# Hybrid layer: state-space branch, attention, router and sixteen-expert mixture

A Trainium2 kernel in Tile, and a series of changes to it. Each change is traced through the code, then its result is given.

The kernel runs one layer over 1024 tokens of width 1024 in phases, each with its own pools, while 40 shared `s4` slots carry the 4 KiB tiles across phases. In the fourth phase a loop over eight blocks of 128 tokens forms the output projection on the tensor engine, stores the residual row to `out` and the normalised row to `h2d`, and routes each token to two experts; `place` and `slots` give each token a slot for each of its two experts, and `early_tables` reads the first tile of expert positions 0 and 8 before routing ends. The fifth phase walks the list `tiles`: it gathers rows of `h2d`, runs the expert's matmuls, adds the result to rows gathered from `out` into `og[n % 3]`, and scatters the sums back. Tracked dependencies order the accesses to `out`, except the pairs that `access` declares to touch other rows. A last phase loops over tiles that did not fit the fixed list.

## The inputs

The reference program's inputs, by name, type and shape:

~~~text
x: float32 [1, 1024, 1024]
mix_norm_gain: float32 [1, 1024]
w_in: float32 [1, 1024, 4096]
b_gate: float32 [1, 2048]
q_gain: float32 [1, 64]
k_gain: float32 [1, 64]
rel_bias: float32 [1, 8, 320]
ssm_lambda_re: float32 [1, 32, 64]
ssm_lambda_im: float32 [1, 32, 64]
ssm_log_step: float32 [1, 32]
ssm_b_re: float32 [1, 32, 64, 16]
ssm_b_im: float32 [1, 32, 64, 16]
ssm_c_re: float32 [1, 32, 16, 64]
ssm_c_im: float32 [1, 32, 16, 64]
ssm_d: float32 [1, 512]
w_glu: float32 [1, 512, 512]
b_glu: float32 [1, 512]
w_branch: float32 [1, 1024, 1024]
w_out: float32 [1, 1024, 1024]
ffn_norm_gain: float32 [1, 1024]
w_group_router: float32 [1, 1024, 4]
group_bias: float32 [1, 4]
w_expert_router: float32 [1, 1024, 16]
expert_bias: float32 [1, 16]
w_e_gate: float32 [1, 16, 1024, 256]
w_e_up: float32 [1, 16, 1024, 256]
w_e_down: float32 [1, 16, 256, 1024]
~~~

## The kernel

This version passes the check below. Parts that the changes do not touch are left out, as marked.

~~~python
import math
from collections import deque
from contextlib import ExitStack, nullcontext
import concourse.bass as bass
import concourse.tile as tile
from concourse import mybir
from concourse._compat import with_exitstack
F32 = mybir.dt.float32
F32R = mybir.dt.float32r
BF = mybir.dt.bfloat16
I32 = mybir.dt.int32
U32 = mybir.dt.uint32
AF = mybir.ActivationFunctionType
OP = mybir.AluOpType
AX = mybir.AxisListType
T = 1024
D = 1024
KB = 8
EPS = 1e-6
BIG = 1e30
NS = 40
NX1 = 7
PAIRED = 4
EARLY = 6
LB = 5
XB = 6
AH = 3
PRE = (0, 1, 2, 4)
FB, FQ = 4, 2
LIGHT, HEAVY, TAIL = (1, 1, 1), (0, 0, 1), (2, 2, 2)
SHARED = 5
SH = 2
@with_exitstack
def hybrid_layer(ctx, tc, a, out):
    nc = tc.nc
    act, dve, pe, pool, sp = nc.scalar, nc.vector, nc.tensor, nc.gpsimd, nc.sync
    const = ctx.enter_context(tc.tile_pool(name="const", bufs=1))
    main = ctx.enter_context(tc.tile_pool(name="main", bufs=NS))
    dram = ctx.enter_context(tc.tile_pool(name="dram", bufs=1, space=bass.MemoryType.DRAM))
    def s4(shape, dt, name):
        return main.tile(shape, dt, name=name, tag="s4")
    def f(ap):
        return ap.bitcast(F32)
    bg = deque()
    def pump(n=1):
        for _ in range(n):
            while bg:
                try:
                    next(bg[0])
                    break
                except StopIteration:
                    bg.popleft()
    ident = const.tile([128, 128], F32, name="ident")
    iot = const.tile([128, 128], F32, name="iot")
    pool.iota(iot, pattern=[[1, 128]], base=0, channel_multiplier=-1, allow_small_or_imprecise_dtypes=True)
    dve.tensor_scalar(ident, iot, 0.0, None, op0=OP.is_equal)
    nhalf = const.tile([128, 16], F32, name="nhalf")
    dve.memset(nhalf, -0.5)
    gmix = const.tile([128, KB], F32, name="gmix")
    hb = const.tile([128, 16], F32, name="hb")
    hg = const.tile([128, 4], F32, name="hg")
    qg = const.tile([128, 1], F32, name="qg")
    kg = const.tile([128, 1], F32, name="kg")
    small = const.tile([128, 16], F32, name="small")
    ss = const.tile([128, KB], F32, name="ss")
    rs = const.tile([128, KB], F32, name="rs")
    ph0, ph1 = ExitStack(), ExitStack()
    nrm = ph0.enter_context(tc.tile_pool(name="nrm", reuse_waits="tile", bufs=1))
    prm = ph1.enter_context(tc.tile_pool(name="prm", reuse_waits="tile", bufs=1))
    x1 = ph1.enter_context(tc.tile_pool(name="x1", reuse_waits="tile", bufs=NX1))
    ps = ph1.enter_context(tc.tile_pool(name="ps1", reuse_waits="tile", bufs=1, space=bass.MemoryType.PSUM))
    def pst(tag, bufs, n=512, p=128):
        t = ps.tile([128, 512], F32, name=tag, tag=tag, bufs=bufs)
        return t[:p, :n]
    def e4(shape, dt, name):
        return x1.tile(shape, dt, name=name, tag="e4")
    def unit_load(src, c0, name):
        lo = s4([128, KB, 128], F32, name + "r")
        sp.dma_start(lo, src[:, c0:c0 + 128].rearrange("(k p) c -> p k c", p=128))
        return lo
    def split(raw, name, new=None):
        hi = (new or s4)(list(raw.shape), F32R, name + "h")
        lo = (new or s4)(list(raw.shape), F32R, name + "l")
        act.activation(hi, raw, AF.Copy)
        dve.tensor_sub(lo, raw, f(hi))
        return hi, lo
# ... lines 87 to 99 left out
    def norm_x(b):
        junk = e4([128, D], F32, "junk")
        act.activation(junk, xt[b], AF.Square, accum_out=ss[:, b:b + 1])
        dve.tensor_scalar(small[:, b:b + 1], ss[:, b:b + 1], 1.0 / D, EPS, op0=OP.mult, op1=OP.add)
        pool.tensor_tensor(rs[:, b:b + 1], small[:, b:b + 1], nhalf[:, :1], op=OP.pow)
        dve.tensor_scalar(xt[b], xt[b], rs[:, b:b + 1], None, op0=OP.mult)
    def x_transpose(p, b, kb):
        pe.transpose(p[:, b % 4 * 128:b % 4 * 128 + 128], xt[b][:, kb * 128:(kb + 1) * 128], ident)
    def h_out(p, half, kb):
        c = slice(512 * half, 512 * half + 512)
        act.activation(hh[kb][:, c], p, AF.Copy, scale=gmix[:, kb:kb + 1])
        dve.scalar_tensor_tensor(hl[kb][:, c], p, gmix[:, kb:kb + 1], f(hh[kb])[:, c],
                                 op0=OP.mult, op1=OP.subtract)
    def u_unit(half, m, step):
        wh, wl = uw[m]
        p = pst("mm", 4)
# ... lines 116 to 121 left out
    with tc.manual_schedule():
# ... lines 123 to 136 left out
        def second(kb):
            p = pst(("tr", "inc")[kb // 2 % 2], 2)
            for b in range(4, 8):
                x_transpose(p, b, kb)
            h_out(p, 1, kb)
        u_unit(0, 2, second)
        uw[3] = split(uw_raw[3], "uw")
        P = {}
        for n, w in (("lstep", 16), ("lre", 16), ("lim", 16)):
            P[n] = prm.tile([128, w], F32, name=n)
# ... lines 147 to 149 left out
        for n in ("bre", "bim", "cre", "cim"):
            if n[0] == "c":
                P[n] = prm.tile([128, 16, 16], F32, name=n)
            sp.dma_start(P[n], a[n])
        tmask = prm.tile([128, 128], F32, name="tmask")
        sp.dma_start(tmask, a["tmask"])
        ztail = prm.tile([128, 128], F32, name="ztail")
        dve.memset(ztail, 0.0)
        dsk = prm.tile([32, 16, 16], F32, name="dsk")
# ... lines 159 to 163 left out
        def pt(name, w=16):
            return prm.tile([128, w], F32, name=name)
# ... lines 166 to 172 left out
        MAGIC = 12582912.0
# ... lines 174 to 180 left out
        PI = 3.1415925
# ... lines 182 to 186 left out
        pw = [prm.tile([128, 16, 9], F32, name=n) for n in ("pwr", "pwi")]
# ... lines 188 to 196 left out
        def pc(k0, k1, bc=None):
            v = [q[:, :, k0:k1] for q in pw]
            return [q.to_broadcast([128, 16, bc]) for q in v] if bc else v
# ... lines 200 to 236 left out
        bb = [prm.tile([128, 16, 16], F32, name=n) for n in ("bbr", "bbi")]
# ... lines 238 to 248 left out
        ncim = prm.tile([128, 16, 16], F32, name="ncim")
        dve.tensor_scalar(ncim, P["cim"], -1.0, None, op0=OP.mult)
        dmask = prm.tile([32, 16], F32, name="dmask")
# ... lines 252 to 254 left out
        bbd = prm.tile([128, 2, 4, 32], F32, name="bbd")
        pool.memset(bbd, 0.0)
    ud = [dram.tile([128, 8, 128], F32, name=f"ud{m}") for m in range(4)]
    gd = [dram.tile([16384 + 128], F32, name=f"gd{m}") for m in range(4)]
    for m in range(4):
        sp.dma_start(gd[m][16384:].rearrange("(p c) -> p c", p=1), ztail[:1])
    yd = [dram.tile([128, 8, 128], F32, name=f"yd{m}") for m in range(4)]
    U, TB, Z = {}, {}, {}
    zd = [dram.tile([128, T], F32, name=f"zd{m}") for m in range(4)]
    ET, YT = {}, {}
    def ssm_e(h):
        sl = slice(8 * h, 8 * h + 8)
        E = [s4([128, 8, 128], F32, "E") for _ in range(2)]
# ... lines 268 to 290 left out
    CAW, TW, US = {}, {}, {}
    def ssm_coef(q):
# ... lines 293 to 296 left out
        CA = e4([128, 2, 4, 8, 16], F32, "CA")
# ... lines 298 to 306 left out
        W = e4([128, 2, 4, 16, 8], F32, "W")
# ... lines 308 to 317 left out
    def ssm_wt(q):
        CA, W = CAW[q]
        WT = e4([128, 2, 512], F32, "WT")
# ... lines 321 to 331 left out
    def ssm_taps(q):
        sl = slice(4 * q, 4 * q + 4)
        CA, W = CAW[q]
# ... lines 335 to 345 left out
        G = e4([128, 4, 128], F32, "G")[:32]
# ... lines 347 to 349 left out
    def ssm_u(q):
        Uq = e4([128, 8, 128], F32, "U")
        sp.dma_start(Uq, bass.AP(tensor=ud[q].tensor, offset=ud[q].offset, ap=[[128, 128], [16384, 8], [1, 128]]))
        US[q] = Uq
    def ssm_tt(q):
        Tt = e4([128, 8, 128], F32, "Tt")
        sp.dma_start(Tt, bass.AP(tensor=gd[q].tensor, offset=gd[q].offset, ap=[[16, 128], [2048, 8], [1, 128]]))
        TB[q] = Tt
    def ssm_mask(q):
        for k in range(1, 8):
            c = TB[q][:, :, 16 * k:16 * k + 16]
            act.activation(c, c, AF.Copy, scale=tmask[:, 16 * k:16 * k + 1])
# ... lines 362 to 375 left out
    def ssm():
# ... lines 377 to 392 left out
        for q in range(4):
# ... lines 394 to 422 left out
            S = e4([128, 2, 4, 128], F32, "S")
# ... lines 424 to 440 left out
            Y = e4([128, 8, 128], F32, "Y")
# ... lines 442 to 500 left out
    def split_next():
        if raws:
            s, t = raws.popleft()
            wts[s].append(split(t, "q"))
            more()
# ... lines 506 to 516 left out
    def norm_qk():
        dst, rn = scale.popleft()
        dst = dst.rearrange("p (h d) -> p h d", h=8)
        dve.tensor_mul(dst, dst, rn[:, :, None].to_broadcast([128, 8, 64]))
# ... lines 521 to 546 left out
    for s in range(3):
        W = wts[s]
        if s:
            qk[s - 1] = [s4([128, 2, 512], F32, "qk") for _ in range(4)]
        for half in range(2):
# ... lines 552 to 579 left out
            st = nrm.tile([128, 2, 4, 8], F32, name="st", tag="st", bufs=2)
            for j in range(4):
                dst = qk[s - 1][2 * half + j // 2][:, j % 2]
                sq = nrm.tile([128, 512], F32, name="sq", tag="sq", bufs=2)
# ... lines 584 to 590 left out
    def norm_rest():
        yield
        while scale:
            norm_qk()
            yield
# ... lines 596 to 602 left out
    wk = ph2.enter_context(tc.tile_pool(name="wk", reuse_waits="tile", bufs=1))
    ps = ph2.enter_context(tc.tile_pool(name="ps2", reuse_waits="tile", bufs=1, space=bass.MemoryType.PSUM))
    yah, yal = [], []
    def load_bias(h):
        t = wk.tile([128, 640], F32, name="bias", tag="bias", bufs=4)
        sp.dma_start(t, a["bias"][h])
        btab[h] = t
    gtd = dram.tile([len(PRE), 128, T], F32, name="gtd")
    def gate_load(m):
        t = s4([128, KB, 128], F32, "gr")
        sp.dma_start(t, a["w_in"][:, 2048 + 128 * m:2176 + 128 * m].rearrange("(k p) c -> p k c", p=128))
        return t
    def gates():
        for j, m in enumerate(PRE):
# ... lines 617 to 625 left out
            for half in range(2):
# ... lines 627 to 634 left out
                gt = wk.tile([128, 512], F32, name="gt", tag="gt", bufs=2)
# ... lines 636 to 639 left out
    def fill(n):
        for _ in range(n):
            next(gate, None)
# ... lines 643 to 651 left out
    SM, PT, OV = {}, {}, {}
# ... lines 653 to 655 left out
    def do_qk(n):
        p, i = divmod(n, 8)
        k0 = 128 * max(i - 4, 0)
        S = [ps.tile([128, 2, 512], F32, name=f"S{o}", tag=f"S{o}", bufs=1) for o in range(2)]
# ... lines 660 to 666 left out
    def do_softmax(n):
# ... lines 668 to 670 left out
        S = [t.rearrange("p h c -> p (h c)") for t in SM.pop(n)]
        sm = wk.tile([128, 4], F32, name="sum", tag="sum", bufs=3)
        prs = []
        for o in range(2):
            sb = wk.tile([128, 640], F32, name="sb", tag="sb", bufs=5)
            mx = wk.tile([128, 1], F32, name="mx", tag="mx", bufs=4)
# ... lines 677 to 684 left out
    def do_tr(n):
# ... lines 686 to 688 left out
        pt = wk.tile([128, 1280], F32, name="pt", tag="pt", bufs=2)
# ... lines 690 to 720 left out
    NI = 32
# ... lines 722 to 762 left out
    tp = ph3.enter_context(tc.tile_pool(name="tp", reuse_waits="tile", bufs=1))
    xp = ph3.enter_context(tc.tile_pool(name="xp", reuse_waits="tile", bufs=8))
    ps = ph3.enter_context(tc.tile_pool(name="ps3", reuse_waits="tile", bufs=1, space=bass.MemoryType.PSUM))
    def h512(name):
        return tp.tile([128, 512], F32, name=name, tag=name, bufs=2)
    def x4(shape, dt, name):
        return xp.tile(shape, dt, name=name, tag="x4")
    def half_unit_load(src, r0, c0):
        t = tp.tile([128, 4, 128], F32, name="hur", tag="hur", bufs=2)
        sp.dma_start(t, src[r0:r0 + 512, c0:c0 + 128].rearrange("(k p) c -> p k c", p=128))
        return t
    def half_unit_split(t):
        w = x4([128, 2, 4, 128], F32R, "hu")
        act.activation(w[:, 0], t, AF.Copy)
        dve.tensor_sub(w[:, 1], t, f(w)[:, 0])
        return w[:, 0], w[:, 1]
    def full_unit_load(c0):
        lo = x4([128, KB, 128], F32, "fur")
        sp.dma_start(lo, a["w_in"][:, c0:c0 + 128].rearrange("(k p) c -> p k c", p=128))
        return lo
    def full_unit_split(lo):
        return split(lo, "fu", x4)
# ... lines 785 to 793 left out
    def u_load(u):
        if u[0] == "g":
            return full_unit_load(2048 + 128 * u[1])
        if u[0] == "b":
            return half_unit_load(a["w_branch"], 512 * u[1], 128 * u[2])
        return half_unit_load(a["w_glu"], 0, 128 * u[1])
    def u_split(u, t):
        return full_unit_split(t) if u[0] == "g" else half_unit_split(t)
# ... lines 802 to 807 left out
    def out_load(n):
        for kb in range(len(wor), len(wor) + n):
            wor.append(x4([128, D], F32, "wor"))
            sp.dma_start(wor[kb], a["w_out"][128 * kb:128 * kb + 128])
    def out_split(n):
        for kb in range(len(woh), len(woh) + n):
            woh.append(s4([128, D], F32R, "woh"))
            wol.append(s4([128, D], F32R, "wol"))
            act.activation(woh[kb], wor[kb], AF.Copy)
            (pool if kb % 2 else dve).tensor_tensor(wol[kb], wor[kb], f(woh[kb]), op=OP.subtract)
# ... lines 818 to 878 left out
    RAW = {}
# ... lines 880 to 898 left out
    rt = ph4.enter_context(tc.tile_pool(name="rt", reuse_waits="tile", bufs=1))
    xp = ph4.enter_context(tc.tile_pool(name="xp4", reuse_waits="tile", bufs=7))
    ps = ph4.enter_context(tc.tile_pool(name="ps4", reuse_waits="tile", bufs=1, space=bass.MemoryType.PSUM))
    h2d = dram.tile([T, D], F32, name="h2d")
    def rtile(name, shape, dt=F32, bufs=1):
        return rt.tile(shape, dt, name=name, tag=name, bufs=bufs)
    def byk(t):
        return t.rearrange("p (k q) -> p q k", k=KB)
    def natural(t):
        return t.rearrange("p (q k) -> p q k", k=KB)
# ... lines 909 to 912 left out
    def regroup(eng, dst, src):
        for d0, s0, n in ((0, 0, 12), (12, 20, 4), (16, 12, 8)):
            eng.tensor_copy(dst[..., d0:d0 + n], src[..., s0:s0 + n])
# ... lines 916 to 919 left out
    regroup(pool, rbias, rbias0)
    wr, wr0 = rtile("wr", [128, KB, 24]), x4([128, KB, 24], F32, "wr0")
    sp.dma_start(wr0, a["w_router"])
    regroup(pool, wr, wr0)
    dve.tensor_mul(wr, wr, gT[:, :, None].to_broadcast([128, KB, 24]))
    wrs = rtile("wrs", [128, KB, 48], F32R)
    dve.tensor_copy(wrs[:, :, :24], wr)
    dve.tensor_sub(wrs[:, :, 24:], wr, f(wrs)[:, :, :24])
    i48 = rtile("i48", [128, 24])[:48]
    dve.tensor_add(i48, ident[:48, :24], ident[:48, 24:48])
    i144 = rtile("i144", [128, 144])
    pool.iota(i144, pattern=[[1, 144]], base=0, channel_multiplier=0, allow_small_or_imprecise_dtypes=True)
    thr = rtile("thr", [128, 16])
    dve.memset(thr[:, :8], 191.5)
# ... lines 934 to 937 left out
    i8 = const.tile([128, 8], F32, name="i8")
    pool.tensor_copy(i8, i144[:, :8])
    num = const.tile([128, 16], F32, name="num")
    pool.tensor_copy(num, i144[:, :16])
    pool.tensor_scalar(num[:, 4:8], num[:, 4:8], 8.0, None, op0=OP.add)
    pool.tensor_scalar(num[:, 8:], num[:, 8:], 4.0, None, op0=OP.subtract)
    full = rtile("full", [128, 2])
    dve.tensor_scalar(full, i144[:, 0:16:8], 1152.0, 128.0, op0=OP.mult, op1=OP.add)
    kofs = rtile("kofs", [128, 16])
    pool.tensor_scalar(kofs, i144[:, :16], -9217.0, None, op0=OP.mult)
    eoff = rtile("eoff", [128, 16])
    pool.iota(eoff, pattern=[[1152, 16]], base=0, channel_multiplier=0, allow_small_or_imprecise_dtypes=True)
    dve.tensor_add(thr, thr, eoff)
    tok1 = rtile("tok1", [128, 8])
    pool.iota(tok1, pattern=[[128, 8]], base=1, channel_multiplier=1, allow_small_or_imprecise_dtypes=True)
    tri = rtile("tri", [128, 128], BF)
    dve.tensor_scalar(tri, iot, 0.0, None, op0=OP.is_gt)
    ones = rtile("ones", [128, 128], BF)
    dve.memset(ones, 1.0)
    cum = rtile("cum", [128, 16], BF)
    dve.tensor_scalar(cum, eoff, 1.0 / 128, None, op0=OP.mult)
    slot = ps.tile([128, 432], F32, name="slot", tag="slot", bufs=1)
    sq2, rs2 = rtile("sq2", [128, 16]), rtile("rs2", [128, 8])
    X1, X1T, LG, CH = {}, {}, {}, {}
    def x1_transpose(b, hf):
        if b >= PAIRED and hf == 0:
            X1T[b] = x4([128, KB, 128], F32, "x1T")
        if b < PAIRED and b % 2 == 0:
            X1T[b, hf] = [s4([128, 4, 256], F32R, n) for n in ("x1h", "x1l")]
        p = pst("tr", 2)
        for i in range(4):
            kb = 4 * hf + i
            pe.transpose(p[:, 128 * i:128 * i + 128], X1[b][:, 128 * kb:128 * kb + 128], ident)
        if b >= PAIRED:
            act.activation(X1T[b][:, 4 * hf:4 * hf + 4].rearrange("p k c -> p (k c)"), p, AF.Copy)
            return
        hi, lo = [t[:, :, 128 * (b % 2):128 * (b % 2) + 128] for t in X1T[b - b % 2, hf]]
        p = p.rearrange("p (k c) -> p k c", k=4)
        act.activation(hi, p, AF.Copy)
        dve.tensor_sub(lo, p, f(hi))
    def logits(b, hf):
        if hf == 0:
            LG[b] = pst("lg", 2)
        for kb in range(4 * hf, 4 * hf + 4):
            mm = pe.matmul(LG[b][:, :24], X1T[b][:, kb], wr[:, kb], start=(kb == 0), stop=(kb == 7))
        return mm
    def pair_logits(b, hf):
        if hf == 0:
            LG[b, 0] = pst("lg", 2, n=256, p=48)
        g = LG[b, 0]
        hi, lo = X1T.pop((b, hf))
        for k in range(4):
            w = wrs[:, 4 * hf + k]
            pe.matmul(g, w, hi[:, k], start=(hf + k == 0), stop=False, skip_group_check=True)
            pe.matmul(g[:24], w[:, :24], lo[:, k], start=False, stop=(hf == 1 and k == 3), skip_group_check=True)
        if hf:
            t = LG[b, 1] = rtile("lgT", [128, 256])[:48]
            act.activation(t, LG.pop((b, 0)), AF.Copy)
    def pair_sum(b):
        t = LG.pop((b, 1))
        g = pst("lg", 2)
        for i in range(2):
            pe.matmul(g[:, 64 * i:64 * i + 24], t[:, 128 * i:128 * i + 128], i48, start=True, stop=True)
            LG[b + i] = g[:, 64 * i:64 * i + 64]
    def choose(b):
        X1T.pop(b, None)
        lg = rtile("lg", [128, 24], bufs=2)
        w = rtile("w", [128, 64], bufs=2)
        ix = rtile("ix", [128, 16], U32, bufs=2)
        g8, e8 = w[:, 0:8], w[:, 8:16]
        gi, ei, pen = w[:, 16:17], w[:, 18:20], w[:, 20:24]
        ge, gs, ngm, dm, e2, w1, wk2 = [w[:, c:c + n] for c, n in
                                        ((24, 4), (28, 1), (29, 1), (30, 1), (31, 1), (32, 1), (34, 2))]
        L16 = w[:, 40:56]
        dve.scalar_tensor_tensor(lg, LG[b][:, :24], rs2[:, b:b + 1], rbias, op0=OP.mult, op1=OP.add)
        dve.max(g8, lg[:, :8])
        dve.max_index(ix[:, :8], g8, lg[:, :8])
        dve.tensor_scalar(ngm, g8[:, 0:1], -1.0, None, op0=OP.mult)
        dve.tensor_copy(gi, ix[:, 0:1])
        act.activation(ge, lg[:, :4], AF.Exp, bias=ngm, accum_out=gs)
        dve.tensor_scalar(pen, grp, gi, -BIG, op0=OP.not_equal, op1=OP.mult)
        dve.tensor_add(L16.rearrange("p (g e) -> p g e", e=4), lg[:, 8:].rearrange("p (g e) -> p g e", e=4),
                       pen[:, :, None].to_broadcast([128, 4, 4]))
        dve.max(e8, L16)
        dve.max_index(ix[:, 8:16], e8, L16)
        dve.tensor_sub(dm, e8[:, 1:2], e8[:, 0:1])
        dve.tensor_copy(ei, ix[:, 8:10])
        last = act.activation(e2, dm, AF.Exp)
        OH = rtile("OH", [128, 2, 16], bufs=2)
        dve.tensor_tensor(OH, i144[:, None, :16].to_broadcast([128, 2, 16]),
                          ei[:, :, None].to_broadcast([128, 2, 16]), op=OP.is_equal)
        mk = rtile("mk", [128, 16], BF, bufs=2)
        dve.tensor_add(mk, OH[:, 0], OH[:, 1])
        dve.tensor_scalar(w1, e2, 1.0, gs, op0=OP.add, op1=OP.mult)
        dve.reciprocal(wk2[:, 0:1], w1)
        dve.tensor_mul(wk2[:, 1:2], wk2[:, 0:1], e2)
        wx = rtile("wx", [128, 2, 2], F32R, bufs=2)
        dve.tensor_scalar(wx[:, 0], wk2, 0.5, None, op0=OP.mult)
        dve.scalar_tensor_tensor(wx[:, 1], wk2, 0.5, f(wx)[:, 0], op0=OP.mult, op1=OP.subtract)
        CH[b] = (OH, mk, f(wx))
        return last
    def place(b):
        OH, mk, wx = CH.pop(b)
        LG_ = LG.pop(b)
        r = LG_[:, 32:48]
        pe.matmul(r, tri, mk, start=True, stop=False, skip_group_check=True)
        pe.matmul(r, ones, cum, start=False, stop=True, skip_group_check=True)
        rk = rtile("rk", [128, 32], bufs=2)
        up, rk = rk[:, :16], rk[:, 16:]
        dve.tensor_tensor(up, r, thr, op=OP.is_gt)
        dve.scalar_tensor_tensor(rk, up, 64.0, r, op0=OP.mult, op1=OP.add)
        dve.tensor_add(cum, cum, mk)
        if b == EARLY - 1:
            n2 = LG_[:, 48:50]
            pe.matmul(n2, ones, cum[:, 0:16:8], start=True, stop=True, skip_group_check=True)
            bump = rtile("bump", [128, 2])
            dve.scalar_tensor_tensor(bump[:1], n2[:1], -1.0, full[:1], op0=OP.mult, op1=OP.add)
            dve.scalar_tensor_tensor(cum[:1, 0:16:8], bump[:1], 0.0, cum[:1, 0:16:8], op0=OP.max, op1=OP.add)
        t2 = rtile("t2", [128, 2, 16], bufs=2)
        lin = rtile("lin", [128, 6], bufs=2)
        dve.tensor_mul(t2, OH, rk[:, None, :].to_broadcast([128, 2, 16]))
        dve.tensor_reduce(lin[:, 0:2], t2, AX.X, OP.add)
        dve.tensor_scalar(lin[:, 2:4], lin[:, 0:2], 1.0 / 128, -0.498, op0=OP.mult, op1=OP.add)
        dve.tensor_scalar(lin[:, 2:4], lin[:, 2:4], MAGIC, MAGIC, op0=OP.add, op1=OP.subtract)
        dve.scalar_tensor_tensor(lin[:, 4:6], lin[:, 2:4], -128.0, lin[:, 0:2], op0=OP.mult, op1=OP.add)
        LR = []
        for kx in range(2):
            L = rtile("L", [128, 128], F32R, bufs=4)
            R = rtile("R", [128, 3, 144], F32R, bufs=4)
            (pool if b < 6 else dve).tensor_scalar(L, i144[:, :128], lin[:, 4 + kx:5 + kx], None, op0=OP.is_equal)
            for j, v in enumerate((tok1[:, b:b + 1], wx[:, 0, kx:kx + 1], wx[:, 1, kx:kx + 1])):
                dve.tensor_scalar(R[:, j], i144, lin[:, 2 + kx:3 + kx], v, op0=OP.is_equal, op1=OP.mult)
            LR.append((L, R))
        CH[b] = LR
    def slots(b):
        for kx, (L, R) in enumerate(CH.pop(b)):
            pe.matmul(slot, L, R.rearrange("p a c -> p (a c)"), start=(b == 0 and kx == 0),
                      stop=(b == 7 and kx == 1), skip_group_check=True)
    def norm(b):
        dve.tensor_scalar(small[:, b:b + 1], sq2[:, 2 * b:2 * b + 1], sq2[:, 2 * b + 1:2 * b + 2], 1.0 / D,
                          op0=OP.add, op1=OP.mult)
        dve.tensor_scalar(small[:, b:b + 1], small[:, b:b + 1], EPS, None, op0=OP.add)
        pool.tensor_tensor(rs2[:, b:b + 1], small[:, b:b + 1], nhalf[:, :1], op=OP.pow)
    def h2_store(b):
        h2 = x4([128, D], F32, "h2")
        act.activation(byk(h2), natural(X1[b]), AF.Copy, scale=rs2[:, b:b + 1])
        pool.tensor_tensor(h2, h2, grow, op=OP.mult)
        sp.dma_start(h2d[128 * b:128 * b + 128], h2)
        X1.pop(b)
    ide = const.tile([128, 2], I32, name="ide")
    ghe = const.tile([128, 2], F32, name="ghe")
    def early_tables():
        te, tg = rtile("tee", [128, 2]), rtile("tge", [128, 2])
        v = slot.rearrange("p (x e c) -> p x e c", x=3, c=9)[:, :, 0:16:8, 0]
        dve.tensor_scalar(te, v[:, 0], 0.0, 4096.0, op0=OP.is_equal, op1=OP.mult)
        dve.scalar_tensor_tensor(ide, v[:, 0], -1.0, te, op0=OP.add, op1=OP.add)
        for i in range(2):
            pool.indirect_dma_start(
                out=xg[i], out_offset=None, in_=h2d[:128 * EARLY],
                in_offset=bass.IndirectOffsetOnAxis(ap=ide[:, i:i + 1], axis=0),
                bounds_check=128 * EARLY - 1, oob_is_err=False)
        dve.tensor_copy(tg, v[:, 1])
        dve.tensor_add(ghe, tg, v[:, 2])
    XE, HE_, OG = {}, {}, {}
    acc = []
    def access(ps_, ins):
        for other, o in acc:
            if other != ps_ and not any(x // 8 == y // 8 and x != y for x in other for y in ps_):
                tc.declare_no_dep(ins.ins, o.ins, reason="other rows of the output")
        acc.append((ps_, ins))
    def early_xpose(i):
        XE[i] = (s4 if i else x4)([128, KB, 128], F32, "xT")
        for hf in range(2):
            p = pst("tr", 2)
            for j in range(4):
                kb = 4 * hf + j
                pe.transpose(p[:, 128 * j:128 * j + 128], xg[i][:, 128 * kb:128 * kb + 128], ident)
            act.activation(XE[i][:, 4 * hf:4 * hf + 4].rearrange("p k c -> p (k c)"), p, AF.Copy)
    def early_gate_up(i, after=None):
        w = RAW[8 * i][0]
        x = XE.pop(i)
        p = pst("mm", 3)
        for kb in range(KB):
            with tc.issue_after(after.ins) if after is not None and kb > 1 else nullcontext():
                pe.matmul(p.rearrange("p (g c) -> p g c", g=2), x[:, kb], w[kb // 2][:, :, kb % 2],
                          start=(kb == 0), stop=(kb == 7))
        sh = s4([128, 768], F32, "sile")
        t = sh[:, :512]
        act.activation(t[:, :256], p[:, :256], AF.Tanh, scale=0.5)
        dve.scalar_tensor_tensor(t[:, :256], t[:, :256], 1.0, p[:, :256], op0=OP.add, op1=OP.mult)
        dve.scalar_tensor_tensor(t[:, 256:], t[:, :256], ghe[:, i:i + 1], p[:, 256:], op0=OP.mult, op1=OP.mult)
        HE_[i] = t, sh[:, 512:]
    def early_hid_t(i):
        t, h = HE_.pop(i)
        p = pst("tr", 2, n=256)
        for j in range(2):
            pe.transpose(p[:, 128 * j:128 * j + 128], t[:, 256 + 128 * j:384 + 128 * j], ident)
        HE_[i] = h
        act.activation(h, p, AF.Copy)
    def early_out(i):
        OG[i] = s4([128, D], F32, "oge")
        pool.memset(OG[i], 0.0)
        g = pool.indirect_dma_start(out=OG[i], out_offset=None, in_=out[:128 * EARLY],
                                    in_offset=bass.IndirectOffsetOnAxis(ap=ide[:, i:i + 1], axis=0),
                                    bounds_check=128 * EARLY - 1, oob_is_err=False)
        access((8 * i,), g)
    def early_down(i):
        h = HE_.pop(i)
        for half in range(2):
            c = slice(512 * half, 512 * half + 512)
            p = pst("mm", 3)
            for k in range(2):
                pe.matmul(p, h[:, 128 * k:128 * k + 128], RAW[8 * i][1][k][:, c], start=(k == 0), stop=(k == 1))
            dve.tensor_add(OG[i][:, c], p, OG[i][:, c])
        access((8 * i,), pool.indirect_dma_start(
            out=out[:128 * EARLY], out_offset=bass.IndirectOffsetOnAxis(ap=ide[:, i:i + 1], axis=0),
            in_=OG[i], in_offset=None, bounds_check=128 * EARLY - 1, oob_is_err=False))
    for b in range(8):
        xr = X1[b] = x4([128, D], F32, "xr")
        sp.dma_start(xr, a["x"][128 * b:128 * b + 128])
        tsl = slice(128 * b, 128 * b + 128)
        for half in range(2):
            c = slice(512 * half, 512 * half + 512)
            p = pst("mm", 3)
            for kb in range(KB):
                pe.matmul(p, mh[kb][:, tsl], woh[kb][:, c], start=(kb == 0), stop=False)
                pe.matmul(p, mh[kb][:, tsl], wol[kb][:, c], start=False, stop=False)
                pe.matmul(p, ml[kb][:, tsl], woh[kb][:, c], start=False, stop=(kb == 7))
                step = (half, kb)
                if step == (0, 3) and b:
                    x1_transpose(b - 1, 1)
                if step == (0, 6) and b:
                    if b > PAIRED:
                        logits(b - 1, 1)
                        choose(b - 1)
                    h2_store(b - 1)
                if step == (1, 4):
                    x1_transpose(b, 0)
                if b in (2, 4):
                    if step in ((0, 5), (0, 7)):
                        pair_logits(b - 2, kb // 6)
                    if step == (1, 1):
                        pair_sum(b - 2)
                        choose(b - 2)
                        choose(b - 1)
                    if step == (1, 6):
                        place(b - 2)
                if b in (3, 5):
                    if step == (0, 1):
                        slots(b - 3)
                        place(b - 2)
                    if step == (0, 5):
                        slots(b - 2)
                if b > PAIRED:
                    if step == (0, 1) and b > PAIRED + 1:
                        slots(b - 2)
                        if b - 2 == EARLY - 1:
                            early_tables()
                    if step == (1, 5):
                        place(b - 1)
                if b == 7 and step == (1, 1):
                    early_xpose(0)
                if step == (1, 7) and b >= PAIRED:
                    logits(b, 0)
            dve.scalar_tensor_tensor(xr[:, c], p, 0.5, xr[:, c], op0=OP.mult, op1=OP.add)
            junk = pst("tr", 2)
            act.activation(junk, xr[:, c], AF.Square, accum_out=sq2[:, 2 * b + half:2 * b + half + 1])
        sp.dma_start(out[128 * b:128 * b + 128], xr)
        norm(b)
        if b == XB:
            xg = [s4([128, D], F32, "xg") for _ in range(2)]
            for t in xg:
                pool.memset(t, 0.0)
        if b == LB:
            RAW[0] = load_expert(0)
    RAW[8] = load_expert(4)
    for i in range(2):
        early_out(i)
    x1_transpose(7, 1)
    early_gate_up(0, logits(7, 1))
    slots(6)
    last_act = choose(7)
    early_xpose(1)
    place(7)
    cntp = pst("lg", 2)
    pe.matmul(cntp[:, :16], ones, cum, start=True, stop=True)
    key = rtile("key", [128, 16])
    cnt = const.tile([128, 16], F32, name="cnt")
    dve.scalar_tensor_tensor(key, cntp[:, :16], 8.0, kofs, op0=OP.mult, op1=OP.add)
    key3 = key.rearrange("p (h e) -> p h e", h=2)[:, :, 1:]
    HE = [128, 2, 7, 7]
# ... lines 1229 to 1231 left out
    rank = const.tile([128, 2, 7], F32, name="rank")
# ... lines 1233 to 1236 left out
    who, whoi = rtile("who", [128, 14]), const.tile([128, 14], I32, name="whoi")
# ... lines 1238 to 1240 left out
    dve.tensor_sub(cnt, cntp[:, :16], eoff)
    slots(7)
    h2_store(7)
    early_hid_t(0)
    early_gate_up(1)
    early_down(0)
    sl = const.tile([128, 288], F32, name="sl")
    id0 = const.tile([128, 1], I32, name="id0")
    gh0 = const.tile([128, 1], F32, name="gh0")
# ... lines 1250 to 1257 left out
    tab = const.tile([128, 2, 13 + SHARED], F32, name="tab")
# ... lines 1259 to 1267 left out
    idp, tep = const.tile([128, 13 + SHARED], I32, name="idp"), rtile("tep", [128, 13 + SHARED])
# ... lines 1269 to 1273 left out
    ph4.close()
    ph5 = ExitStack()
    sm = ph5.enter_context(tc.tile_pool(name="sm", reuse_waits="tile", bufs=1))
    ps = ph5.enter_context(tc.tile_pool(name="ps5", reuse_waits="tile", bufs=1, space=bass.MemoryType.PSUM))
    og = [sm.tile([128, D], F32, name=f"og{i}") for i in range(3)]
    NUM = {0: 0, 8: 4}
    def number(p):
        if p not in NUM:
            c = 7 * (p // 8) + p % 8 - 1
            NUM[p] = nc.values_load(whoi[0:1, c:c + 1], engines=[mybir.EngineType.SP], min_val=0, max_val=15,
                                    skip_runtime_bounds_check_because="a sum of one of the numbers 1 to 15")
        return NUM[p]
    WT = {}
    def split_expert(e):
        WT[e] = ([], [])
        for i, t in enumerate(RAW[e][0]):
            WT[e][0].append(split(t, "w1"))
            yield
        for t in RAW[e][1]:
            WT[e][1].append(split(t, "w2"))
            yield
    tiles = [None, None, ((0, 8), id0, gh0)]
    JS = [0, 5, 1, 6, 2, 7, 3, 4]
    for j in JS[1:]:
        for p_, c in (((j,), j - 1), ((j, 8 + j), 13 + j), ((8 + j,), 6 + j)):
            if len(p_) == 1 or j < SHARED:
                tiles.append((p_, idp[:, c:c + 1], tab[:, 1, c:c + 1]))
    XT, HID = {}, {}
    def gather(n):
        return pool.indirect_dma_start(out=xg[n % 3], out_offset=None, in_=h2d,
                                in_offset=bass.IndirectOffsetOnAxis(ap=tiles[n][1], axis=0),
                                bounds_check=T - 1, oob_is_err=False)
    def gather_out(n):
        access(tiles[n][0], pool.indirect_dma_start(
            out=og[n % 3], out_offset=None, in_=out,
            in_offset=bass.IndirectOffsetOnAxis(ap=tiles[n][1], axis=0),
            bounds_check=T - 1, oob_is_err=False))
    def scatter(n):
        access(tiles[n][0], pool.indirect_dma_start(
            out=out, out_offset=bass.IndirectOffsetOnAxis(ap=tiles[n][1], axis=0),
            in_=og[n % 3], in_offset=None, bounds_check=T - 1, oob_is_err=False))
    def xpose(n):
        both = len(tiles[n][0]) == 2
        hi = s4([128, KB, 128], F32 if both else F32R, "xT" if both else "xh")
        lo = None if both else sm.tile([128, KB, 128], F32R, name="xl", tag="xl", bufs=3)
        for hf in range(2):
            p = pst("tr", 2)
            for i in range(4):
                kb = 4 * hf + i
                pe.transpose(p[:, 128 * i:128 * i + 128], xg[n % 3][:, 128 * kb:128 * kb + 128], ident)
            c = hi[:, 4 * hf:4 * hf + 4].rearrange("p k c -> p (k c)")
            act.activation(c, p, AF.Copy)
            if lo is not None:
                dve.tensor_sub(lo[:, 4 * hf:4 * hf + 4].rearrange("p k c -> p (k c)"), p, f(c))
        XT[n] = (hi, lo)
    def gate_up(n, mid, step):
        es, _, gcol = tiles[n]
        hi, lo = XT.pop(n)
        p = pst("h", 2)
        pv = p.rearrange("p (g c) -> p g c", g=2)
        for kb in range(KB):
            if lo is None:
                for i, e in enumerate(es):
                    c = slice(64 * i, 64 * i + 64)
                    pe.matmul(pv[c], hi[:, kb, c], RAW[e][0][kb // 2][:, :, kb % 2], start=(kb == 0), stop=(kb == 7))
            else:
                wh, wl = [t[:, :, kb % 2] for t in WT[es[0]][0][kb // 2]]
                pe.matmul(pv, hi[:, kb], wh, start=(kb == 0), stop=False)
                pe.matmul(pv, hi[:, kb], wl, start=False, stop=False)
                pe.matmul(pv, lo[:, kb], wh, start=False, stop=(kb == 7))
            if kb == 3:
                mid()
            if kb % 2:
                step()
        t = sm.tile([128, 512], F32, name="sil", tag="sil", bufs=2)
        act.activation(t[:, :256], p[:, :256], AF.Tanh, scale=0.5)
        dve.scalar_tensor_tensor(t[:, :256], t[:, :256], 1.0, p[:, :256], op0=OP.add, op1=OP.mult)
        dve.scalar_tensor_tensor(t[:, 256:], t[:, :256], gcol, p[:, 256:], op0=OP.mult, op1=OP.mult)
        HID[n] = t
    def hid_t(n):
        both = len(tiles[n][0]) == 2
        t = HID.pop(n)
        p = pst("ht", 1, n=256)
        for i in range(2):
            pe.transpose(p[:, 128 * i:128 * i + 128], t[:, 256 + 128 * i:384 + 128 * i], ident)
        hi = sm.tile([128, 256], F32 if both else F32R, name="hif" if both else "hih",
                     tag="hif" if both else "hih", bufs=1 if both else 2)
        lo = None
        act.activation(hi, p, AF.Copy)
        if not both:
            lo = sm.tile([128, 256], F32R, name="hil", tag="hil", bufs=2)
            dve.tensor_sub(lo, p, f(hi))
        HID[n] = (hi, lo)
    def down(n, step):
        es = tiles[n][0]
        hi, lo = HID.pop(n)
        for half in range(2):
            c = slice(512 * half, 512 * half + 512)
            p = pst("y", 2)
            for k in range(2):
                ks = slice(128 * k, 128 * k + 128)
                if lo is None:
                    for i, e in enumerate(es):
                        pe.matmul(p[64 * i:64 * i + 64], hi[:, 128 * k + 64 * i:128 * k + 64 * i + 64],
                                  RAW[e][1][k][:, c], start=(k == 0), stop=(k == 1))
                else:
                    wh, wl = WT[es[0]][1][k]
                    pe.matmul(p, hi[:, ks], wh[:, c], start=(k == 0), stop=False)
                    pe.matmul(p, hi[:, ks], wl[:, c], start=False, stop=False)
                    pe.matmul(p, lo[:, ks], wh[:, c], start=False, stop=(k == 1))
            dve.tensor_add(og[n % 3][:, c], p, og[n % 3][:, c])
            step()
        scatter(n)
    NT = len(tiles)
    seq = [p for j in JS for p in (j, 8 + j)]
    for p in seq[2:4]:
        RAW[p] = load_expert(number(p))
    xg.append(s4([128, D], F32, "xg"))
    pool.memset(xg[2], 0.0)
    gather(2)
    last = gather(3)
    with tc.issue_after(last.ins):
        for t in og:
            pool.memset(t, 0.0)
    with tc.issue_after(last_act.ins), tc.issue_after(last_dve.ins):
        xpose(2)
    for n in range(2, NT + 1):
        if n < NT:
            es = tiles[n][0]
            i = seq.index(es[-1])
            alone = len(es) == 1
            if alone and i + 2 < 16:
                RAW[seq[i + 2]] = load_expert(number(seq[i + 2]))
            if n + 1 < NT and len(tiles[n + 1][0]) == 1:
                bg.append(split_expert(tiles[n + 1][0][0]))
            if n + 2 < NT:
                gather(n + 2)
            if n != 3:
                gather_out(n)
            if n + 1 < NT:
                xpose(n + 1)
            gate_up(n, (lambda: hid_t(n - 1)) if n > 2 else (lambda: None), pump)
        else:
            hid_t(n - 1)
        if n > 2:
            down(n - 1, pump)
        if n == 3:
            gather_out(n)
        while bg:
            pump()
    ph5.close()
    ph6 = ExitStack()
    sm = ph6.enter_context(tc.tile_pool(name="ov", reuse_waits="tile", bufs=1))
    ps = ph6.enter_context(tc.tile_pool(name="ps6", reuse_waits="tile", bufs=1, space=bass.MemoryType.PSUM))
    ov = sm
    took, over, cols = [ov.tile([128, 16], F32, name=n) for n in ("took", "over", "cols")]
# ... lines 1430 to 1436 left out
    most = ov.tile([128, 1], F32, name="most")
    dve.tensor_reduce(most, cols, AX.X, OP.max)
    cnti = ov.tile([128, 17], I32, name="cnti")
    dve.tensor_copy(cnti[:, :16], cols)
    dve.tensor_copy(cnti[:, 16:], most)
    idx, tel = ov.tile([128, 144], I32, name="idx"), ov.tile([128, 144], F32, name="tel")
# ... lines 1443 to 1446 left out
    idd = dram.tile([128, 144], I32, name="idd")
    ghd = dram.tile([128, 144], F32, name="ghd")
# ... lines 1449 to 1451 left out
    with tc.If(most > 1):
        for e in range(16):
            mine = nc.values_load(cnti[0:1, e:e + 1], min_val=0, max_val=9)
            with tc.If(mine > 1):
                t1, t2 = load_expert((0, 1, 2, 3, 12, 13, 14, 15, 4, 5, 6, 7, 8, 9, 10, 11)[e])
                with tc.For_i(1, mine) as j:
                    xo = sm.tile([128, D], F32, name="xo")
                    yo = sm.tile([128, D], F32, name="yo")
                    io = sm.tile([128, 1], I32, name="io")
                    go = sm.tile([128, 1], F32, name="go")
                    sp.dma_start(io, idd[:, bass.ds(j + 9 * e, 1)])
                    sp.dma_start(go, ghd[:, bass.ds(j + 9 * e, 1)])
                    dve.memset(xo, 0.0)
                    dve.memset(yo, 0.0)
# ... lines 1466 to 1480 left out
                    t = sm.tile([128, 512], F32, name="so")
# ... lines 1482 to 1487 left out
                    ht = sm.tile([128, 256], F32, name="ho")
# ... lines 1489 to 1498 left out
def _layout(i):
    import numpy as np
    def g(n):
        return np.asarray(i[n])[0]
    def pair(v):
        return v.reshape(16, 2, 64, -1).transpose(1, 2, 0, 3).reshape(128, 16, -1)
    def swap(v):
        return v.reshape(4, 8, 16, -1).transpose(0, 2, 1, 3).reshape(512, -1)
# ... lines 1507 to 1509 left out
    o = {
# ... lines 1511 to 1514 left out
        "qg": np.tile(g("q_gain"), 2)[:, None],
        "kg": np.tile(g("k_gain"), 2)[:, None],
# ... lines 1517 to 1540 left out
def kernel(**inputs):
# ... lines 1542 to 1547 left out
    for name, v in _layout(inputs).items():
        arrays[f"in_{name}"] = v
        a[name] = nc.dram_tensor(f"in_{name}", v.shape, _mybir.dt.from_np(v.dtype), kind="ExternalInput").ap()
    out = nc.dram_tensor("out_y", (T, D), F32, kind="ExternalOutput").ap()
# ... lines 1552 to 1556 left out
~~~

## The check

Each version is built for the chip and then run in the instruction-level simulator with its race detector on. The run must end, and the outputs must be finite and agree with the reference within bounds. A version can fail by a data race (a PSUM bank conflict among them), a semaphore race, a deadlock, NaN or inf, wrong values, a read of memory that it has not written, or a refusal by the build. The simulator fills memory that was never written with NaN and refuses most reads of bytes that still belong to an earlier tile. Tile gives a tile its slot at its first write; tiles of one tag take their slots in the order in which the code first writes them, while other ready work may be reordered; a deadlock over slots is found when the kernel is built.

## Change 1, to the kernel above

~~~diff
--- before.py
+++ after.py
@@ -1,6 +1,6 @@
 import math
 from collections import deque
-from contextlib import ExitStack, nullcontext
+from contextlib import ExitStack
 import concourse.bass as bass
 import concourse.tile as tile
 from concourse import mybir
@@ -20,9 +20,8 @@
 BIG = 1e30
 NS = 40
 NX1 = 7
-PAIRED = 4
 EARLY = 6
-LB = 5
+LB = 6
 XB = 6
 AH = 3
 PRE = (0, 1, 2, 4)
@@ -960,15 +959,15 @@
     sq2, rs2 = rtile("sq2", [128, 16]), rtile("rs2", [128, 8])
     X1, X1T, LG, CH = {}, {}, {}, {}
     def x1_transpose(b, hf):
-        if b >= PAIRED and hf == 0:
+        if b >= 6 and hf == 0:
             X1T[b] = x4([128, KB, 128], F32, "x1T")
-        if b < PAIRED and b % 2 == 0:
+        if b < 6 and b % 2 == 0:
             X1T[b, hf] = [s4([128, 4, 256], F32R, n) for n in ("x1h", "x1l")]
         p = pst("tr", 2)
         for i in range(4):
             kb = 4 * hf + i
             pe.transpose(p[:, 128 * i:128 * i + 128], X1[b][:, 128 * kb:128 * kb + 128], ident)
-        if b >= PAIRED:
+        if b >= 6:
             act.activation(X1T[b][:, 4 * hf:4 * hf + 4].rearrange("p k c -> p (k c)"), p, AF.Copy)
             return
         hi, lo = [t[:, :, 128 * (b % 2):128 * (b % 2) + 128] for t in X1T[b - b % 2, hf]]
@@ -979,8 +978,7 @@
         if hf == 0:
             LG[b] = pst("lg", 2)
         for kb in range(4 * hf, 4 * hf + 4):
-            mm = pe.matmul(LG[b][:, :24], X1T[b][:, kb], wr[:, kb], start=(kb == 0), stop=(kb == 7))
-        return mm
+            pe.matmul(LG[b][:, :24], X1T[b][:, kb], wr[:, kb], start=(kb == 0), stop=(kb == 7))
     def pair_logits(b, hf):
         if hf == 0:
             LG[b, 0] = pst("lg", 2, n=256, p=48)
@@ -1113,14 +1111,13 @@
                 kb = 4 * hf + j
                 pe.transpose(p[:, 128 * j:128 * j + 128], xg[i][:, 128 * kb:128 * kb + 128], ident)
             act.activation(XE[i][:, 4 * hf:4 * hf + 4].rearrange("p k c -> p (k c)"), p, AF.Copy)
-    def early_gate_up(i, after=None):
+    def early_gate_up(i):
         w = RAW[8 * i][0]
         x = XE.pop(i)
         p = pst("mm", 3)
         for kb in range(KB):
-            with tc.issue_after(after.ins) if after is not None and kb > 1 else nullcontext():
-                pe.matmul(p.rearrange("p (g c) -> p g c", g=2), x[:, kb], w[kb // 2][:, :, kb % 2],
-                          start=(kb == 0), stop=(kb == 7))
+            pe.matmul(p.rearrange("p (g c) -> p g c", g=2), x[:, kb], w[kb // 2][:, :, kb % 2],
+                      start=(kb == 0), stop=(kb == 7))
         sh = s4([128, 768], F32, "sile")
         t = sh[:, :512]
         act.activation(t[:, :256], p[:, :256], AF.Tanh, scale=0.5)
@@ -1167,13 +1164,13 @@
                 if step == (0, 3) and b:
                     x1_transpose(b - 1, 1)
                 if step == (0, 6) and b:
-                    if b > PAIRED:
-                        logits(b - 1, 1)
-                        choose(b - 1)
+                    if b == 7:
+                        logits(6, 1)
+                        choose(6)
                     h2_store(b - 1)
                 if step == (1, 4):
                     x1_transpose(b, 0)
-                if b in (2, 4):
+                if b >= 2 and b % 2 == 0:
                     if step in ((0, 5), (0, 7)):
                         pair_logits(b - 2, kb // 6)
                     if step == (1, 1):
@@ -1182,22 +1179,19 @@
                         choose(b - 1)
                     if step == (1, 6):
                         place(b - 2)
-                if b in (3, 5):
+                if b >= 3 and b % 2:
                     if step == (0, 1):
                         slots(b - 3)
                         place(b - 2)
                     if step == (0, 5):
                         slots(b - 2)
-                if b > PAIRED:
-                    if step == (0, 1) and b > PAIRED + 1:
-                        slots(b - 2)
-                        if b - 2 == EARLY - 1:
+                        if b == 7:
                             early_tables()
-                    if step == (1, 5):
-                        place(b - 1)
-                if b == 7 and step == (1, 1):
+                if b == 7 and step == (1, 6):
                     early_xpose(0)
-                if step == (1, 7) and b >= PAIRED:
+                if step == (1, 5) and b == 7:
+                    place(6)
+                if step == (1, 7) and b >= 6:
                     logits(b, 0)
             dve.scalar_tensor_tensor(xr[:, c], p, 0.5, xr[:, c], op0=OP.mult, op1=OP.add)
             junk = pst("tr", 2)
@@ -1214,7 +1208,8 @@
     for i in range(2):
         early_out(i)
     x1_transpose(7, 1)
-    early_gate_up(0, logits(7, 1))
+    logits(7, 1)
+    early_gate_up(0)
     slots(6)
     last_act = choose(7)
     early_xpose(1)
@@ -1408,8 +1403,7 @@
                 bg.append(split_expert(tiles[n + 1][0][0]))
             if n + 2 < NT:
                 gather(n + 2)
-            if n != 3:
-                gather_out(n)
+            gather_out(n)
             if n + 1 < NT:
                 xpose(n + 1)
             gate_up(n, (lambda: hid_t(n - 1)) if n > 2 else (lambda: None), pump)
~~~

The change pairs blocks 4 and 5 in the router, moves `load_expert(0)`, `early_tables` and `early_xpose(0)` later, drops `issue_after` from `early_gate_up`, and makes the first `gather_out(n)` unconditional. Two things are to be checked: whether the 40 `s4` slots cover `x1h`, `x1l`, `xg` and `load_expert(0)` in first-write order, and whether `og[0]` holds rows of `out` that include `scatter(2)` when `down(3)` adds.

`woh` and `wol` hold 16 `s4` tiles through the block loop; counting `mh` and `ml`, eight each, against the same tag leaves 8 of 40. Each pair of blocks takes four, an `x1h` and an `x1l` for each `hf`. Blocks 4 and 5 first write theirs at `b` 4 step (1, 4) and `b` 5 step (0, 3), after `pair_logits(2, ...)` last read the previous four at `b` 4 steps (0, 5) and (0, 7). Their own last readers run at `b` 6 steps (0, 5) and (0, 7). Only after block 6 come `xg`, two slots, then `load_expert(0)`, indexed as four plus two tiles. Demand is 4, then 8, and every release precedes the write needing it.

At `n` 3 `gather_out(3)` is issued twice. The first fills `og[0]` before `scatter(2)`; the second, under `if n == 3`, follows `down(2)` and overwrites those rows. In `access`, `(0, 8)` meets `(5,)`: 0 // 8 equals 5 // 8, so the edge from `scatter(2)` stays. `down(3)` adds at `n` 4, after the second gather.

Verdict: it passes the check.

Result: the version passed the check.

## Change 2, to the kernel above

~~~diff
--- before.py
+++ after.py
@@ -1299,17 +1299,23 @@
             if len(p_) == 1 or j < SHARED:
                 tiles.append((p_, idp[:, c:c + 1], tab[:, 1, c:c + 1]))
     XT, HID = {}, {}
+    acc = []
     def gather(n):
         return pool.indirect_dma_start(out=xg[n % 3], out_offset=None, in_=h2d,
                                 in_offset=bass.IndirectOffsetOnAxis(ap=tiles[n][1], axis=0),
                                 bounds_check=T - 1, oob_is_err=False)
+    def access(n, ins):
+        for m, o in acc:
+            if m != n and not any(x // 8 == y // 8 and x != y for x in tiles[m][0] for y in tiles[n][0]):
+                tc.declare_no_dep(ins.ins, o.ins, reason="other rows of the output")
+        acc.append((n, ins))
     def gather_out(n):
-        access(tiles[n][0], pool.indirect_dma_start(
+        access(n, pool.indirect_dma_start(
             out=og[n % 3], out_offset=None, in_=out,
             in_offset=bass.IndirectOffsetOnAxis(ap=tiles[n][1], axis=0),
             bounds_check=T - 1, oob_is_err=False))
     def scatter(n):
-        access(tiles[n][0], pool.indirect_dma_start(
+        access(n, pool.indirect_dma_start(
             out=out, out_offset=bass.IndirectOffsetOnAxis(ap=tiles[n][1], axis=0),
             in_=og[n % 3], in_offset=None, bounds_check=T - 1, oob_is_err=False))
     def xpose(n):
~~~

The change defines a second `acc` and a second `access`, keyed by tile number, just before `gather_out` and `scatter`, which now pass `n`. Two things are to be checked: whether every `early_out` and `early_down` call runs while the first `access` is still bound, and whether accesses to `out` that can share rows, those of the early tiles included, stay ordered under the new list.

`early_out(0)`, `early_out(1)` and `early_down(0)` stand before `ph4.close()`, and they pass `(8 * i,)`. The second `def access` stands after that close, below `tiles`, and the printed code below it calls it only from `gather_out` and `scatter`, both of which pass a number. The call of `early_down` for 1 is among the lines left out, and no line is left out between that close and the last phase; the early calls therefore meet the tuple form.

`acc = []` rebinds the list, so no early entry is compared any more. An absent comparison makes no `declare_no_dep`; every tracked dependency on `out` between the early DMAs and the later ones stays, which only adds order. Among the listed tiles the tuples are all distinct, so `m != n` says what `other != ps_` said. `gather_out(n)` and `scatter(n)` keep their edge, and so do `(0, 8)` and `(5,)`, because 0 // 8 equals 5 // 8 and 0 differs from 5. The edges dropped join tiles of different halves, and `regroup` keeps each group of four, from which a token takes both experts, inside one half; or they join tiles such as `(1,)` and `(1, 9)`, which hold different slots of one expert. Those rows are disjoint.

Verdict: it passes the check.

Result: the version passed the check.

## Change 3, on top of change 1

~~~diff
--- before.py
+++ after.py
@@ -1403,7 +1403,8 @@
                 bg.append(split_expert(tiles[n + 1][0][0]))
             if n + 2 < NT:
                 gather(n + 2)
-            gather_out(n)
+            if n != 3:
+                gather_out(n)
             if n + 1 < NT:
                 xpose(n + 1)
             gate_up(n, (lambda: hid_t(n - 1)) if n > 2 else (lambda: None), pump)
@@ -1411,8 +1412,6 @@
             hid_t(n - 1)
         if n > 2:
             down(n - 1, pump)
-        if n == 3:
-            gather_out(n)
         while bg:
             pump()
     ph5.close()
~~~

The change makes the first `gather_out(n)` in the expert loop run only for `n != 3` and deletes the later call under `if n == 3`. Two things are to be checked: whether `og[0]` holds the rows of `out` named by `tiles[3]` when `down(3)` adds to it, and whether each other `gather_out(n)` follows every earlier `scatter` that can write its rows.

`tiles[3]` is `((5,), ...)` and uses `og[3 % 3]`, which is `og[0]`. Before `down(3)` that buffer has one possible source of rows of `out`, `gather_out(3)`. The condition `if n != 3` skips it at the top of iteration 3, and the call under `if n == 3` is gone. What remains is `pool.memset(t, 0.0)` over `og`. At `n` 4 `down(3)` computes `dve.tensor_add(og[n % 3][:, c], p, og[n % 3][:, c])` on zeros, and `scatter(3)` replaces whole rows of `out` with that sum.

Each other `gather_out(n)` precedes only `scatter(n - 1)` of the earlier scatters. `(13,)` follows `(5,)` and `(1,)` follows `(13,)`, other halves; `(1, 9)` follows `(1,)`, other slots of the same expert. The rest of `JS` repeats this pattern, so those gathers are in order.

Every token in tile 3 therefore loses the residual stored from `xr` and whatever earlier tiles had added, and keeps only the product of expert position 5 and what later tiles add.

Verdict: it gives wrong values.

Result: the version gave wrong values.

~~~text
output 0 (1, 1024, 1024): relative error 1.709e-01 (under 2e-2 is asked for); farthest at (0, 769, 919): -0.011115700006484985 for -114.04347229003906
~~~

## Change 4, on top of change 1

~~~diff
--- before.py
+++ after.py
@@ -1080,20 +1080,24 @@
         h2 = x4([128, D], F32, "h2")
         act.activation(byk(h2), natural(X1[b]), AF.Copy, scale=rs2[:, b:b + 1])
         pool.tensor_tensor(h2, h2, grow, op=OP.mult)
-        sp.dma_start(h2d[128 * b:128 * b + 128], h2)
+        st = sp.dma_start(h2d[128 * b:128 * b + 128], h2)
         X1.pop(b)
+        if b >= EARLY:
+            for g in gathers:
+                tc.declare_no_dep(st.ins, g.ins, reason="rows of later blocks")
     ide = const.tile([128, 2], I32, name="ide")
     ghe = const.tile([128, 2], F32, name="ghe")
+    gathers = []
     def early_tables():
         te, tg = rtile("tee", [128, 2]), rtile("tge", [128, 2])
         v = slot.rearrange("p (x e c) -> p x e c", x=3, c=9)[:, :, 0:16:8, 0]
         dve.tensor_scalar(te, v[:, 0], 0.0, 4096.0, op0=OP.is_equal, op1=OP.mult)
         dve.scalar_tensor_tensor(ide, v[:, 0], -1.0, te, op0=OP.add, op1=OP.add)
         for i in range(2):
-            pool.indirect_dma_start(
-                out=xg[i], out_offset=None, in_=h2d[:128 * EARLY],
+            gathers.append(pool.indirect_dma_start(
+                out=xg[i], out_offset=None, in_=h2d,
                 in_offset=bass.IndirectOffsetOnAxis(ap=ide[:, i:i + 1], axis=0),
-                bounds_check=128 * EARLY - 1, oob_is_err=False)
+                bounds_check=T - 1, oob_is_err=False))
         dve.tensor_copy(tg, v[:, 1])
         dve.tensor_add(ghe, tg, v[:, 2])
     XE, HE_, OG = {}, {}, {}
@@ -1134,9 +1138,10 @@
     def early_out(i):
         OG[i] = s4([128, D], F32, "oge")
         pool.memset(OG[i], 0.0)
-        g = pool.indirect_dma_start(out=OG[i], out_offset=None, in_=out[:128 * EARLY],
+        g = pool.indirect_dma_start(out=OG[i], out_offset=None, in_=out,
                                     in_offset=bass.IndirectOffsetOnAxis(ap=ide[:, i:i + 1], axis=0),
-                                    bounds_check=128 * EARLY - 1, oob_is_err=False)
+                                    bounds_check=T - 1, oob_is_err=False)
+        tc.declare_no_dep(g.ins, xstore.ins, reason="rows of later blocks")
         access((8 * i,), g)
     def early_down(i):
         h = HE_.pop(i)
@@ -1147,8 +1152,8 @@
                 pe.matmul(p, h[:, 128 * k:128 * k + 128], RAW[8 * i][1][k][:, c], start=(k == 0), stop=(k == 1))
             dve.tensor_add(OG[i][:, c], p, OG[i][:, c])
         access((8 * i,), pool.indirect_dma_start(
-            out=out[:128 * EARLY], out_offset=bass.IndirectOffsetOnAxis(ap=ide[:, i:i + 1], axis=0),
-            in_=OG[i], in_offset=None, bounds_check=128 * EARLY - 1, oob_is_err=False))
+            out=out, out_offset=bass.IndirectOffsetOnAxis(ap=ide[:, i:i + 1], axis=0),
+            in_=OG[i], in_offset=None, bounds_check=T - 1, oob_is_err=False))
     for b in range(8):
         xr = X1[b] = x4([128, D], F32, "xr")
         sp.dma_start(xr, a["x"][128 * b:128 * b + 128])
@@ -1196,7 +1201,7 @@
             dve.scalar_tensor_tensor(xr[:, c], p, 0.5, xr[:, c], op0=OP.mult, op1=OP.add)
             junk = pst("tr", 2)
             act.activation(junk, xr[:, c], AF.Square, accum_out=sq2[:, 2 * b + half:2 * b + half + 1])
-        sp.dma_start(out[128 * b:128 * b + 128], xr)
+        xstore = sp.dma_start(out[128 * b:128 * b + 128], xr)
         norm(b)
         if b == XB:
             xg = [s4([128, D], F32, "xg") for _ in range(2)]
@@ -1411,8 +1416,6 @@
             hid_t(n - 1)
         if n > 2:
             down(n - 1, pump)
-        if n == 3:
-            gather_out(n)
         while bg:
             pump()
     ph5.close()
~~~

The change widens the early gathers and scatters to all of `h2d` and `out`, declares no dependency between them and certain later-block stores, and deletes the `gather_out` call under `if n == 3`. Two things are to be checked: whether each pair given to `declare_no_dep` touches disjoint rows, and whether the rows `gather_out(3)` puts in `og[0]` include what `scatter(2)` writes.

`early_tables` runs at `b` 7 step (0, 5), right after `slots(5)`, so `ide` names tokens 0 to 767; an empty slot becomes 4095, beyond `bounds_check=T - 1`. The stores given to `declare_no_dep` in `h2_store` are those of blocks 6 and 7, rows 768 to 1023. `xstore` in `early_out` is the store of block 7, rows 896 to 1023. Each declared pair touches disjoint rows.

`tiles[2]` is `(0, 8)` and `tiles[3]` is `(5,)`. Positions 0 and 5 lie in one half, and `access` keeps their order because such tiles can share tokens. At `n` 3 the only remaining `gather_out(3)` stands above `gate_up`, while `scatter(2)` comes later in that iteration, inside `down(2)`. The kept dependency makes `scatter(2)` wait for the gather's read, so `og[0]` receives rows without tile 2's sums.

At `n` 4 `down(3)` adds to those old rows and `scatter(3)` writes them over `out`. A token in both tiles loses its contribution from tile 2.

Verdict: it gives wrong values.

Result: the version gave wrong values.

~~~text
output 0 (1, 1024, 1024): relative error 7.767e-02 (under 2e-2 is asked for); farthest at (0, 769, 919): 1.130873203277588 for -114.04347229003906
~~~

## Change 5, on top of change 1

~~~diff
--- before.py
+++ after.py
@@ -1036,8 +1036,7 @@
         return last
     def place(b):
         OH, mk, wx = CH.pop(b)
-        LG_ = LG.pop(b)
-        r = LG_[:, 32:48]
+        r = LG.pop(b)[:, 32:48]
         pe.matmul(r, tri, mk, start=True, stop=False, skip_group_check=True)
         pe.matmul(r, ones, cum, start=False, stop=True, skip_group_check=True)
         rk = rtile("rk", [128, 32], bufs=2)
@@ -1045,12 +1044,6 @@
         dve.tensor_tensor(up, r, thr, op=OP.is_gt)
         dve.scalar_tensor_tensor(rk, up, 64.0, r, op0=OP.mult, op1=OP.add)
         dve.tensor_add(cum, cum, mk)
-        if b == EARLY - 1:
-            n2 = LG_[:, 48:50]
-            pe.matmul(n2, ones, cum[:, 0:16:8], start=True, stop=True, skip_group_check=True)
-            bump = rtile("bump", [128, 2])
-            dve.scalar_tensor_tensor(bump[:1], n2[:1], -1.0, full[:1], op0=OP.mult, op1=OP.add)
-            dve.scalar_tensor_tensor(cum[:1, 0:16:8], bump[:1], 0.0, cum[:1, 0:16:8], op0=OP.max, op1=OP.add)
         t2 = rtile("t2", [128, 2, 16], bufs=2)
         lin = rtile("lin", [128, 6], bufs=2)
         dve.tensor_mul(t2, OH, rk[:, None, :].to_broadcast([128, 2, 16]))
@@ -1403,7 +1396,8 @@
                 bg.append(split_expert(tiles[n + 1][0][0]))
             if n + 2 < NT:
                 gather(n + 2)
-            gather_out(n)
+            if n != 3:
+                gather_out(n)
             if n + 1 < NT:
                 xpose(n + 1)
             gate_up(n, (lambda: hid_t(n - 1)) if n > 2 else (lambda: None), pump)
~~~

The change removes the `bump` added to `cum` in `place(EARLY - 1)` and limits the first `gather_out(n)` in the expert loop to `n != 3`. Two things are to be checked: whether no token of blocks 6 and 7 takes a slot in the tiles `early_tables` has already read, and whether the remaining `gather_out(3)` comes after `scatter(2)` and before `down(3)`.

In `place`, a token's rank is `tri` applied to `mk` plus the running total in `cum`, offset by 1152 per expert position. `full` is that offset plus 128, the end of a position's first tile, and the removed lines raised `cum` to it for positions 0 and 8 after block 5. Now `place(6)` continues from the bare count. Blocks 0 to 5 make 768 × 2 choices over 16 experts, an average of 96, under 128. A position 0 token of block 6 with rank 96 gets `rk` 96, tile column 0. `early_tables` read that column at `b` 7 step (0, 5), while `slots(6)` runs after the loop; the row then held zero, so `ide` became 4095 and the gather skips it.

Nothing serves it later: `tiles` gives position 0 only 64 rows of `((0, 8), id0, gh0)`, and the overflow loop, `tc.For_i(1, mine)`, starts past column 0.

`gather_out(3)` now runs once, after `down(2)` issues `scatter(2)` and before `down(3)` at `n` 4, so that place holds. The late tokens in the early tiles still lose an expert's output.

Verdict: it gives wrong values.

Result: the version gave wrong values.

~~~text
output 0 (1, 1024, 1024): relative error 1.100e-01 (under 2e-2 is asked for); farthest at (0, 883, 626): 1.3601120710372925 for 106.54537200927734
~~~
